# A change to a kernel

A Trainium2 kernel in Tile. Each change is traced through the code before it is run; then its result is given, and at the end why.

## The inputs

From the reference program:

~~~python
D_MODEL = 1024
BATCH = 1
SEQ = 256
DEPTH = 1
GLA_HEADS = 4
GLA_DK = 128
GLA_DV = 128
GLA_RANK = 16
GLA_TAU = 16.0
GLA_CHUNK = 16
DIL_PATTERNS = ((128, 1), (512, 4), (2048, 16))
DIL_GROUPS = 3
DIL_HEADS = 4
DIL_DH = 128
DIL_BLOCK = 128
N_GROUPS = 4
EXPERTS_PER_GROUP = 8
N_EXPERTS = N_GROUPS * EXPERTS_PER_GROUP
TOP_K = 2
D_EXPERT = 512
MOE_BLOCK = 128
EPS = 1e-6
GLA_QK_W = GLA_HEADS * GLA_DK
GLA_V_W = GLA_HEADS * GLA_DV
DIL_W = DIL_HEADS * DIL_DH
SPLIT_SIZES = (GLA_QK_W, GLA_QK_W, GLA_V_W, GLA_V_W, GLA_RANK) + (DIL_W,) * (3 * DIL_GROUPS)
IN_COLS = sum(SPLIT_SIZES)
SPLIT_POINTS = tuple(int(v) for v in np.cumsum(SPLIT_SIZES)[:-1])
ALIBI_SLOPES = tuple(2.0 ** (-8.0 * (i + 1) / (DIL_GROUPS * DIL_HEADS)) for i in range(DIL_GROUPS * DIL_HEADS))
DEPTH_2 = 2
HEAD_DIM = 64
A_HEADS = D_MODEL // 256
B_HEADS = D_MODEL // 256
C_HEADS = D_MODEL // 128
A_WIDTH = A_HEADS * HEAD_DIM
B_WIDTH = B_HEADS * HEAD_DIM
C_WIDTH = C_HEADS * HEAD_DIM
def setup_inputs(seed=0):
    out = dict(first_inputs(seed))
    for name, value in second_inputs(seed + 1).items():
        if name != "x":
            out[name + "_2"] = value
    return out
def setup_inputs(seed=0):
    import zlib
    import numpy as np
    out = dict(_drawn_inputs(seed))
    spreads = {}
    factors = {'dil_k_norm_g': 4.219,
     'b_branch_gate': 4.479,
     'b_router_group': 8.0,
     'rw_k_k_2': 4.023,
     'router_b_2': 2.765}
    for name, (base, spread) in spreads.items():
        noise = np.random.default_rng([zlib.crc32(name.encode()), seed]).standard_normal(out[name].shape)
        drawn = base * np.exp(spread * noise) if base else spread * noise
        out[name] = jnp.asarray(drawn.astype(out[name].dtype))
    for name, factor in factors.items():
        out[name] = (out[name] * factor).astype(out[name].dtype)
    return out
~~~

## The kernel

This version passes the check below. Parts that the changes do not touch are left out, as marked.

~~~python
import numpy as np
from collections import deque
from contextlib import ExitStack
import concourse.bass as bass
from concourse import mybir
F32 = mybir.dt.float32
F32R = mybir.dt.float32r
I32 = mybir.dt.int32
U32 = mybir.dt.uint32
AF = mybir.ActivationFunctionType
ALU = mybir.AluOpType
AX = mybir.AxisListType
PSUM = bass.MemoryType.PSUM
D, S = 1024, 256
# ... lines 15 to 28 left out
def _consts():
# ... lines 30 to 32 left out
    cst = {}
    cst["ident"] = (r == c).astype(f)
    cst["ones"] = np.ones((128, 128), f)
    cst["bones"] = (r // 64 == c // 64).astype(f)
    c0, cst = cst, {}
# ... lines 38 to 44 left out
    for t in range(2):
        m = []
        for window, d in DIL:
# ... lines 48 to 50 left out
            m.append(np.where(ok, -dist.astype(f), f(NEG)))
# ... lines 52 to 61 left out
    c1, cst = cst, {}
# ... lines 63 to 96 left out
def prep(I):
    I = {k: np.asarray(v) for k, v in I.items()}
# ... lines 99 to 107 left out
    pv["glag"] = _fm(I["gla_out_norm_g"])
# ... lines 109 to 144 left out
    for l in range(2):
# ... lines 146 to 150 left out
        wz.append(np.stack([_kt(w[:, idx], 8) for idx in (
            rb + b(512), rb + 512 + b(512), np.concatenate([kc, vc, ks, kw]), q)]))
        wz5.append(_kt(w[:, np.concatenate([vs, vw, cb + 1280 + b(24)])], 8))
        wz6.append(_kt(w[:, np.concatenate([256 + b(256), b(256)])], 8))
        cw = [I[n][l].reshape(2, 16, 64, 128).transpose(0, 2, 1, 3).reshape(128, 2048)
              for n in ("nsa_kc_w1_2", "nsa_vc_w1_2")]
        wc.append(np.concatenate(cw, 1))
        rows_of = {"a": b(256), "b": 256 + b(256), "c": 512 + qperm}
        w = I["w_out_2"][l][np.concatenate([rows_of[m][128 * j:128 * j + 128] for m, j in MIXED])]
        wo.append(np.stack([_kt(w[c:c + 512], 4) for c in (0, 512)]))
        w = I["ple_gate_w_2"][l]
        wpg.append(np.stack([_kt(w[:, c:c + 512], 8) for c in (0, 512)]))
        wpp.append(_kt(I["ple_proj_w_2"][l], 2))
# ... lines 164 to 168 left out
        sm2.append(a)
# ... lines 170 to 184 left out
class Bank:
    def __init__(self, k, t):
        self.k, self.t, self.q = k, t, set()
    def mm(self, out, lhsT, rhs, q=(0, 4), stop=True, **kw):
        qs = set(range(*q))
        new = not (qs & self.q)
        assert new or qs <= self.q
        self.q |= qs
        return self.k.nc.tensor.matmul(out, lhsT, rhs, start=new, stop=stop, skip_group_check=True, **kw)
    def tr(self, out, in_, ident):
        return self.k.nc.tensor.transpose(out, in_, ident)
class Stream:
    def __init__(self, k, plan, base):
        self.k, self.plan, self.i, self.issued, self.tiles = k, plan, 0, 0, []
        self.pools, self.free, self.phase, self.last = [base], [RING], None, None
    def widen(self, pool, n, phase):
        self.pools.append(pool)
        self.free.append(n)
# ... lines 203 to 208 left out
    def fill(self):
        while self.issued < len(self.plan):
# ... lines 211 to 218 left out
            self.tiles.append((j, t))
# ... lines 220 to 225 left out
        self.tiles[self.i] = None
        self.i += 1
        return t
class Kern:
# ... lines 230 to 233 left out
        self.squares, self.coming, self.sums, self.todo = deque(), deque(), None, None
    def bank(self):
        return Bank(self, self.psum.tile([128, 512], F32, name="ps"))
    def act(self, out, in_, func, **kw):
        sc = self.nc.scalar
        if func in (AF.Ln, AF.Exp):
            if self.actset != "le":
                with self.after(self.lastact):
                    sc.preload_act_table_set("natural_log_exp_and_others")
                self.actset = "le"
            r = sc.activation(out, in_, func, **kw)
            self.lastle = (self.nc.cur_bb, r)
            return r
        if func in (AF.Square, AF.Copy, AF.Abs):
            return sc.activation(out, in_, func, **kw)
        self.actset = None
        r = sc.activation(out, in_, func, **kw)
        self.lastact = (self.nc.cur_bb, r)
        return r
# ... lines 253 to 256 left out
    def cp(self, out, in_):
        self.nc.scalar.copy(out, in_)
    def vec(self, name, j=0):
        o, n = self.off["pv"][name]
        return self.pv[:, o + j:o + j + 1]
    def cst(self, name):
        which = next(w for w in ("c0", "c1", "c2") if name in self.off[w])
        o, n = self.off[which][name]
        return getattr(self, which)[:, o:o + n]
    def rstd(self, src, n, scale, eps, floor=None, out=None):
        nc = self.nc
        y = self.tmp.tile([128, 512], F32, name="rsy")[:, :n] if out is None else out
        t = self.tmp.tile([128, 512], F32, name="rst", bufs=1)[:, :n]
        if floor is not None:
            nc.vector.tensor_scalar(src, src, floor, None, op0=ALU.max)
        self.act(y, src, AF.Ln, scale=scale, bias=self.eps[eps])
        self.act(y, y, AF.Exp, scale=-0.5)
        nc.vector.tensor_scalar(src, src, scale, eps, op0=ALU.mult, op1=ALU.add)
        nc.vector.scalar_tensor_tensor(t, y, -0.5, y, op0=ALU.mult, op1=ALU.mult)
        nc.vector.tensor_mul(t, t, src)
        nc.vector.scalar_tensor_tensor(y, t, 1.5, y, op0=ALU.add, op1=ALU.mult)
        return y
# ... lines 279 to 281 left out
    def changed(self, x, k, n=2, late=False):
        if late:
            self.coming.append([3, x, k, n])
        else:
            self.square(x, k, n)
        if self.gain:
            for i in range(k, k + n):
                g, hi = self.vec(self.gain, i), self.raw[0][:, i]
                self.act(hi, x[:, i], AF.Copy, scale=g)
                self.nc.vector.scalar_tensor_tensor(self.raw[1][:, i], x[:, i], g, hi.bitcast(F32), op0=ALU.mult, op1=ALU.subtract)
    def square(self, x, k, n):
        sq = self.tmp.tile([128, 2, S], F32, name="mt")[:, :n]
        r = self.act(sq, x[:, k:k + n], AF.Square)
        if self.ends and self.actset is None:
            self.lastact = (self.nc.cur_bb, r)
        self.squares.append((sq, x, k))
        if self.ends and k < 6:
            for i in range(k, k + n):
                self.act(x[:, i], x[:, i], AF.Copy, scale=self.vec("g_final", i))
# ... lines 301 to 308 left out
    def add_squares(self):
        (sq, x, k), ones = self.squares.popleft(), self.cst("ones")
# ... lines 311 to 313 left out
        for i in range(sq.shape[1]):
            if not self.routed:
                b.mm(b.t[:, :S], ones, sq[:, i])
                continue
            o, n = self.off["sm1"][self.routed[0]][0], self.routed[1]
            for t in range(2):
                ts = slice(128 * t, 128 * t + 128)
                b.mm(b.t[:, t:t + 1], sq[:, i, ts], ones[:, 0:1])
# ... lines 322 to 328 left out
        b, self.sums = self.sums, None
# ... lines 330 to 332 left out
    def factors(self, pool, more=None):
        self.row, self.col = pool.tile([128, S], F32, name="row"), pool.tile([128, 2], F32, name="col")
        self.have = False
        def todo():
            self.rstd(self.sum_squares(), S, 1.0 / D, 1e-6, out=self.row)
# ... lines 338 to 340 left out
            for t in range(2):
                b.tr(b.t[:, 128 * t:128 * t + 128], self.row[:, 128 * t:128 * t + 128], self.cst("ident"))
# ... lines 343 to 362 left out
    def beside(self, gen, late=False):
        self.bg.append(gen)
        if not late:
            self.step(self.bg.pop())
    def step(self, gen):
        try:
            next(gen)
            self.bg.append(gen)
# ... lines 371 to 384 left out
    def mm3(self, b, n, w, c, h, k):
        s, h0, h1 = slice(n * 128 - c, n * 128 - c + 128), h[0][:, k], h[1][:, k]
# ... lines 387 to 390 left out
    def dense_fm(self, h, evict, kc=8, ncol=512, stagger=False):
# ... lines 392 to 394 left out
        for k, c, wh, wl in self.weights(kc, ncol):
            if stagger and k >= kc // 2:
                late.append((k, c, (wh, wl)))
# ... lines 398 to 407 left out
    def dense_tm(self, h, evict, kc=8, ncol=512):
        hh, hl = h
        banks = [self.bank() for _ in range(2)]
        for k, c, wh, wl in self.weights(kc, ncol):
            for t in range(2):
                ts = slice(128 * t, 128 * t + 128)
# ... lines 414 to 428 left out
    def plan(self):
        A, p = self.A, []
        half = lambda ap: [ap[:, i * (ap.shape[-1] // 2):(i + 1) * (ap.shape[-1] // 2)] for i in range(2)]
        for ph in self.phases:
# ... lines 433 to 442 left out
            if ph == "ffn0":
                for j in range(11):
                    q.append(A["f13"][j])
                    if j and j % 2 == 0:
                        q.append(A["f2"][:, (j // 2 - 1) * 4096:(j // 2) * 4096])
                q.append(A["f2"][:, 20480:])
# ... lines 449 to 456 left out
    def run(self):
        tc, nc, A = self.tc, self.nc, self.A
        with ExitStack() as ctx:
# ... lines 460 to 462 left out
            self.tmp = pool("tmp", 2)
# ... lines 464 to 533 left out
    def prepare(self):
# ... lines 535 to 538 left out
        for w, g in (("wr", "n2g"), ("wr2", "g_ffn1")):
            o, n = self.off["sm1"][w]
            for k in range(8):
                c = self.sm1[:, o + k * (n // 8):o + (k + 1) * (n // 8)]
                nc.vector.tensor_scalar(c, c, self.vec(g, k), None, op0=ALU.mult)
            yield
        yield from self.rope()
    def block1(self, x, early):
        tc, nc = self.tc, self.nc
        with ExitStack() as late, ExitStack() as ctx:
            gates = late.enter_context(tc.tile_pool(reuse_waits="tile", name="b1g", bufs=1, side="right")).tile([128, 16, S], F32, name="gates")
            pool = ctx.enter_context(tc.tile_pool(reuse_waits="tile", name="b1", bufs=1))
            work = ctx.enter_context(tc.tile_pool(reuse_waits="tile", name="att", bufs=2))
# ... lines 552 to 557 left out
            def norm():
                for k in range(8):
                    t = self.tmp.tile([128, S], F32, name="sq")
                    nc.vector.scalar_tensor_tensor(t, x[:, k], self.vec("n1g", k), self.row, op0=ALU.mult, op1=ALU.mult)
# ... lines 562 to 565 left out
            oraw = pool.tile([128, 4, S], F32, name="oraw")
            self.gla(work, raw, h, a2, oraw, graw)
            self.beside(self.prepare(), late=True)
            self.dilated(work, h, oa)
            def finish():
                self.act(gates[:, 0:8], gates[:, 0:8], AF.Sigmoid)
                for c in (slice(0, 2), slice(2, 4)):
                    t = self.tmp.tile([128, 2, S], F32, name="mt")
                    with self.after(self.lastact):
                        self.act(t, graw[:, c], AF.Sigmoid)
                    nc.vector.tensor_mul(oraw[:, c], oraw[:, c], graw[:, c])
                    nc.vector.tensor_mul(oraw[:, c], oraw[:, c], t)
                    self.hilo(og[0][:, c], og[1][:, c], oraw[:, c])
                    yield
            for j in range(4):
                def ev(n, p, j=j):
                    for i in range(2):
                        m = 4 * j + n + i
                        if j < 2:
                            nc.vector.tensor_scalar(gates[:, m], p[:, i], self.vec("bbg", m), None, op0=ALU.add)
                        else:
                            self.act(gates[:, m], p[:, i], AF.Sigmoid, bias=self.vec("bbg", m))
# ... lines 588 to 599 left out
            def ev(n, p):
                t = self.tmp.tile([128, 2, S], F32, name="mt")
# ... lines 602 to 606 left out
    def gla(self, work, raw, h, a2, oraw, graw):
        nc = self.nc
        hh, hl = raw
        ident = self.cst("ident")
        la = work.tile([128, 2, 512], F32, name="la", bufs=1)
        gv = work.tile([128, 2, 512], F32, name="gv", bufs=1)
        gT, gm = self.cst("gT"), self.cst("gmask").bitcast(U32)[:, None, :].to_broadcast([128, 2, 128])
        sc = 128 ** -0.5
        att = [work.tile([128, 2, 128], F32, name=f"att{i}", bufs=1) for i in range(2)]
        for a in att:
            nc.gpsimd.memset(a, 0.0)
        def log_decay():
            o, n = self.off["sm1"]["lr"]
            lr = self.sm1[:, o:o + n].rearrange("p (k c) -> p k c", k=8)
            lrh = work.tile([128, 8, 16], F32R, name="lrh", bufs=1)
            lrl = work.tile([128, 8, 16], F32R, name="lrl", bufs=1)
            self.hilo(lrh, lrl, lr)
            ga = work.tile([17, S], F32, name="ga", bufs=1)
            nc.vector.memset(ga, 1.0)
            while not self.have:
                yield
            b = self.bank()
            for k in range(8):
                b.mm(b.t[:16, :S], lrh[:, k], hh[:, k], q=(0, 1))
                b.mm(b.t[:16, :S], lrh[:, k], hl[:, k], q=(0, 1))
                b.mm(b.t[:16, :S], lrl[:, k], hh[:, k], q=(0, 1))
            nc.vector.tensor_mul(ga[:16], b.t[:16, :S], self.row[:16])
            yield
            for t in range(2):
                b = self.bank()
                b.mm(b.t, ga[:, 128 * t:128 * t + 128], a2)
                ab = work.tile([128, 512], F32, name="ab")
                self.act(ab, b.t, AF.Abs)
                self.act(ab, ab, AF.Exp, scale=-1.0)
                self.act(ab, ab, AF.Ln, bias=1.0)
                nc.vector.scalar_tensor_tensor(la[:, t], b.t, 0.0, ab, op0=ALU.min, op1=ALU.subtract)
                nc.vector.tensor_scalar(la[:, t], la[:, t], 1.0 / 16.0, None, op0=ALU.mult)
            yield
        def before(hd):
            if not hd:
                yield from log_decay()
            hs = slice(hd * 128, hd * 128 + 128)
            e = [work.tile([128, S], F32, name=nm) for nm in ("eD", "eN", "eB")]
            es[hd] = e
            b = self.bank()
            v = b.t.rearrange("p (t a c) -> p t a c", t=2, a=2)
            for t in range(2):
                b.mm(b.t[:, 256 * t:256 * t + 256], la[:, t, hs], gT[:, :256])
            b.mm(v[:, 1, 1, 0:32], la[:, 0, hs], gT[:, 256:288])
            r2 = lambda a: a.rearrange("p (t c) -> p t c", t=2)
            self.act(r2(e[1]), v[:, :, 0], AF.Exp, scale=-1.0)
            self.act(r2(e[0]), v[:, :, 0], AF.Exp)
            self.act(r2(e[2]), v[:, :, 1], AF.Exp)
            yield
        def after(hd, kin, qin, qx, eB):
            hs = slice(hd * 128, hd * 128 + 128)
            b = self.bank()
            ktm = work.tile([128, 2, 128], F32, name="ktm")
            for t in range(2):
                b.tr(b.t[:, t * 128:t * 128 + 128], kin[:, t * 128:t * 128 + 128], ident)
            self.cp(ktm, b.t[:, :S].rearrange("p (t c) -> p t c", t=2))
            b = self.bank()
            for t in range(2):
                ts = slice(128 * t, 128 * t + 128)
                b.mm(b.t[:, ts], kin[:, ts], qin[:, ts])
# ... lines 672 to 707 stand in the diff
        self.dense_tm(raw, lambda t, p: self.act(gv[:, t], p, AF.Copy, scale=self.col[:, t:t + 1]))
        for hd in range(4):
            kin, qin, qx = [work.tile([128, S], F32, name=nm) for nm in ("kin", "qin", "qx")]
            def ev(n, p, now=pre):
                if n == 0:
                    self.finish(now)
                    eD, eN, eB = es[hd]
                    nc.vector.tensor_mul(kin, p[:, 0], eN)
                    nc.vector.scalar_tensor_tensor(qin, p[:, 1], sc, eD, op0=ALU.mult, op1=ALU.mult)
                    nc.vector.scalar_tensor_tensor(qx, p[:, 1], sc, eB, op0=ALU.mult, op1=ALU.mult)
                else:
                    self.cp(graw[:, hd], p[:, 0])
            if hd < 3:
                pre = before(hd + 1)
                self.beside(pre)
            self.dense_fm(h, ev, ncol=384)
            self.beside(after(hd, kin, qin, qx, es[hd][2]), late=True)
    def dilated(self, work, h, out):
        nc = self.nc
        ident = self.cst("ident")
        def norm(o, gain, n, p):
            m = p.shape[1]
            sq = self.tmp.tile([128, 512], F32, name="mt")[:, :m * S]
            self.act(sq, p.rearrange("p a s -> p (a s)"), AF.Square)
            yield
            b = self.bank()
            b.mm(b.t[:, :m * S], self.cst("ones"), sq)
            r = self.rstd(b.t[:, :m * S], m * S, 1.0 / 128, 1e-6)
            for i in range(m):
                nc.vector.scalar_tensor_tensor(o[:, n + i], p[:, i], gain(n + i),
                                               r[:, i * S:(i + 1) * S], op0=ALU.mult, op1=ALU.mult)
        def attend(hd, t, qk, v, deps):
            for d in deps:
                yield from d
            n = 128 * (t + 1)
            ts = slice(128 * t, 128 * t + 128)
            dm = self.cst(f"dm{t}")
            s = work.tile([128, 3, S], F32, name="s")
            for g in range(3):
                b = self.bank()
                b.mm(b.t[:, :n], qk[0][:, g, ts], qk[1][:, g, :n])
                nc.vector.scalar_tensor_tensor(s[:, g, :n], dm[:, g * n:(g + 1) * n], SLOPES[4 * g + hd],
                                               b.t[:, :n], op0=ALU.mult, op1=ALU.add)
            st = work.tile([128, 4], F32, name="st")
            nc.vector.tensor_reduce(st[:, 0:1], s[:, :, :n], axis=AX.XY, op=ALU.max, negate=True)
            self.act(s[:, :, :n], s[:, :, :n], AF.Exp, bias=st[:, 0:1], accum_out=st[:, 1:2])
            nc.vector.reciprocal(st[:, 2:3], st[:, 1:2])
            nc.vector.tensor_scalar(s[:, :, :n], s[:, :, :n], st[:, 2:3], None, op0=ALU.mult)
            for _ in range(3):
                yield
            nj = 3 * (t + 1)
            pt = work.tile([128, 6, 128], F32, name="pt")
            for j0 in range(0, nj, 4):
                b = self.bank()
                m = min(4, nj - j0)
                for j in range(j0, j0 + m):
                    g, jt = divmod(j, t + 1)
                    b.tr(b.t[:, (j - j0) * 128:(j - j0 + 1) * 128], s[:, g, jt * 128:jt * 128 + 128], ident)
                self.cp(pt[:, j0:j0 + m], b.t[:, :m * 128].rearrange("p (j c) -> p j c", j=m))
                yield
            o = self.bank()
            for j in range(nj):
                g, jt = divmod(j, t + 1)
                o.mm(o.t[:, :128], v[:, jt, g * 128:g * 128 + 128], pt[:, j])
            self.hilo(out[0][:, hd, ts], out[1][:, hd, ts], o.t[:, :128])
        gq = work.tile([128, 3], F32, name="gq", bufs=1)
        o = self.off["pv"]["dqg"][0]
        nc.vector.tensor_scalar(gq, self.pv[:, o:o + 3], 128 ** -0.5, None, op0=ALU.mult)
        gain = {"dqg": lambda j: gq[:, j:j + 1], "dkg": lambda j: self.vec("dkg", j)}
        for hd in range(4):
            qk, deps = [], []
            for nm in ("dqg", "dkg"):
                o = work.tile([128, 3, S], F32, name=nm)
                def ev(n, p):
                    deps.append(norm(o, gain[nm], n, p))
                    self.beside(deps[-1])
                self.dense_fm(h, ev, ncol=384)
                qk.append(o)
            v = work.tile([128, 2, 384], F32, name="dv")
            self.dense_tm(h, lambda t, p: self.cp(v[:, t], p), ncol=384)
            for t in range(2):
                self.beside(attend(hd, t, qk, v, deps), late=True)
# ... lines 790 to 807 left out
    def places(self, pool, oh1, oh2, n, beside, count=False):
        nc = self.nc
        At = pool.tile([128, 2, n], F32, name="At")
        ps = pool.tile([128, 2, n], F32, name="pos")
        added = nc.vector.tensor_add(At, oh1, oh2)
        b = self.bank()
        for t in range(2):
            o = b.t[:, n * t:n * t + n]
            b.mm(o, self.cst("triu"), At[:, t])
            if t:
                b.mm(o, self.cst("ones"), At[:, 0])
            if count:
                b.mm(b.t[:, 2 * n:3 * n], self.cst("ones"), At[:, t])
# ... lines 821 to 824 left out
        nc.vector.scalar_tensor_tensor(ps, pv, 1.0, At, op0=ALU.add, op1=ALU.mult)
        if count:
            return ps, b.t[:, 2 * n:3 * n].rearrange("p (c e) -> p c e", c=2)
        return ps
# ... lines 829 to 844 left out
    def overflow(self, pool, x, xs, rs, wo, fi, n, units, w13, w2, of13=None):
# ... lines 846 to 850 left out
        with tc.If(rv != 0, preferred_fallthrough_block=False):
            b = self.bank()
            for t in range(2):
                b.tr(b.t[:n, 128 * t:128 * t + 128], wo[:, t], self.cst("ident"))
# ... lines 855 to 857 left out
            for t in range(2):
                dg = self.tmp.tile([128, S], F32, name="sq")
                nc.vector.tensor_scalar(dg[:, :128], self.cst("ident"), rs[:, t:t + 1], None, op0=ALU.mult)
                b.mm(b.t[:, 128 * t:128 * t + 128], self.cst("ones"), dg[:, :128])
            for k in range(8):
                nc.vector.scalar_tensor_tensor(xs[:, k], x[:, k], self.vec(keep, k), b.t[:, :S], op0=ALU.mult, op1=ALU.mult)
            def first():
                nc.vector.tensor_scalar(ec[:, 0:1], ec[:, 0:1], 4.0, None, op0=ALU.add)
            def unit(i, e):
                nc.vector.scalar_tensor_tensor(ec[:, 1:2], ec[:, 0:1], float(e), self.cst("pidx")[:32],
                                               op0=ALU.add, op1=ALU.is_equal)
                sel = self.tmp.tile([128, 512], F32, name="rst", bufs=1)
                nc.vector.tensor_scalar(sel[:32, :128], self.cst("ones")[:32], ec[:, 1:2], None, op0=ALU.mult)
# ... lines 871 to 873 left out
                for k in range(8):
                    w = self.tmp.tile([128, 512], F32, name="rsy")
# ... lines 876 to 886 left out
                t = self.tmp.tile([128, 2, S], F32, name="mt")
                self.act(t, bg[0].t.rearrange("p (c s) -> p c s", c=2), AF.Silu)
                nc.vector.tensor_mul(t, t, bg[1].t.rearrange("p (c s) -> p c s", c=2))
                wb = self.tmp.tile([128, S], F32, name="sq")
# ... lines 891 to 893 left out
                for c in range(2):
                    for f in range(2):
                        w = self.tmp.tile([128, 512], F32, name="rsy")
# ... lines 897 to 905 left out
    def route_in(self, work, x, n, b0, htm=None):
        nc = self.nc
        rs = work.tile([128, 2], F32, name="rs")
        lg = work.tile([128, 2, n], F32, name="lg")
        if htm is None:
            htm = [work.tile([128, 2, 1024], F32R, name="htm" + c) for c in "hl"]
        b = self.sum_squares()
        nc.vector.tensor_copy(rs, self.rstd(b[:, :2], 2, 1.0 / D, 1e-6))
# ... lines 914 to 916 left out
        def split(k0, t):
            b = self.bank()
            for k in range(k0, k0 + 4):
                b.tr(b.t[:, (k - k0) * 128:(k - k0 + 1) * 128], x[:, k, 128 * t:128 * t + 128], self.cst("ident"))
# ... lines 921 to 926 left out
    def gathered(self, out, htm, P, g):
        nc, n = self.nc, P.shape[-1]
        for k in range(8):
# ... lines 930 to 933 left out
            for o, c in out:
                o, i = o[:, k], b.t[:, c:c + o.shape[-1]]
                if k % 2:
                    self.act(o, i, AF.Copy, scale=self.vec(g, k))
                else:
                    r = nc.vector.tensor_scalar(o, i, self.vec(g, k), None, op0=ALU.mult)
# ... lines 940 to 949 left out
    def over_flag(self, pool, Wt, ps, n, cap):
# ... lines 951 to 954 left out
        if isinstance(cap, int):
            nc.vector.tensor_scalar(wo, ps, float(cap), None, op0=ALU.is_gt)
        else:
            nc.vector.tensor_tensor(wo, ps, cap, op=ALU.is_gt)
# ... lines 959 to 961 left out
        b.mm(b.t[0:1, 0:1], cnt, self.cst("ones")[:, 0:1], q=(0, 1))
        nc.vector.tensor_scalar(fi, b.t[0:1, 0:1], 0.0, None, op0=ALU.is_gt)
        return wo, fi
    def moe1(self, x):
        tc, nc = self.tc, self.nc
        ident = self.cst("ident")
        with tc.tile_pool(reuse_waits="tile", name="m1", bufs=1) as pool:
# ... lines 969 to 978 left out
            ps = self.places(pool, oh1, oh2, 32, subs[:2])
# ... lines 980 to 982 left out
            def onehot(n):
                P = pool.tile([128, 2, S], F32R, name="P")
                for t in range(2):
                    nc.vector.tensor_tensor(v3(P[:, t]), bc(ps[:, t, 8 * n:8 * n + 8]), io(8), op=ALU.is_equal)
# ... lines 987 to 994 left out
            def rest():
# ... lines 996 to 1006 left out
                f["over"] = (("n2g", pw, lambda: self.finish(weighted(Wt))), rs) + self.over_flag(pool, Wt, ps, 32, CAP1)
                yield from weighted(Wt)
                f["pw"] = pw
            def weighted(Wt):
                for t in range(2):
                    for g0 in (0, 4):
                        Pw = self.tmp.tile([128, 512], F32, name="rsy")
                        nc.vector.tensor_tensor(v3(Pw), bc(ps[:, t, 4 * g0:4 * g0 + 16]), io(16), op=ALU.is_equal)
                        nc.vector.tensor_tensor(v3(Pw), v3(Pw), bc(Wt[:, t, 4 * g0:4 * g0 + 16]), op=ALU.mult)
                        b = self.bank()
                        for g in range(4):
                            b.tr(b.t[:, g * 128:g * 128 + 128], Pw[:, g * 128:g * 128 + 128], ident)
                        self.cp(pw[:, g0:g0 + 4, 128 * t:128 * t + 128], b.t.rearrange("p (g c) -> p g c", g=4))
# ... lines 1020 to 1023 left out
    def experts1(self, x, pool, gather, rest, rsl, f, subs):
        tc, nc = self.tc, self.nc
        ident = self.cst("ident")
# ... lines 1027 to 1034 left out
        one = lambda i: bass.ds(i, 1)
        with tc.tile_pool(reuse_waits="tile", name="m1e", bufs=1) as work:
# ... lines 1037 to 1040 left out
            for g in range(8):
# ... lines 1042 to 1047 left out
                for k in range(8):
# ... lines 1049 to 1053 left out
                    for a in range(2):
                        for e in range(4):
                            acc[a].mm(acc[a].t[32 * e:32 * e + 32], xg[:, k, 128 * (g % 2) + 32 * e:128 * (g % 2) + 32 * e + 32],
                                      w[e // 2][:, e % 2, a], q=(e, e + 1), tile_position=(0, 32 * e))
                    self.tick()
                sg = work.tile([128, 512], F32, name="sg", tag="sg")
                self.act(sg, acc[0].t, AF.Silu, scale=rsl[:, g:g + 1])
                nc.vector.scalar_tensor_tensor(sg, acc[1].t, rsl[:, g:g + 1], sg, op0=ALU.mult, op1=ALU.mult)
                b = self.bank()
                hT = work.tile([128, 4, 128], F32, name="hT", tag="hT")
                for k in range(4):
                    b.tr(b.t[:, k * 128:k * 128 + 128], sg[:, k * 128:k * 128 + 128], ident)
                self.cp(hT, b.t.rearrange("p (k c) -> p k c", k=4))
                acc = [self.bank() for _ in range(2)]
                for k in range(4):
                    w = [self.W.get().rearrange("p (e a c) -> p e a c", e=2, a=2) for _ in range(2)]
                    for a in range(2):
                        for e in range(4):
                            acc[a].mm(acc[a].t[32 * e:32 * e + 32], hT[:, k, 32 * e:32 * e + 32],
                                      w[e // 2][:, e % 2, a], q=(e, e + 1), tile_position=(0, 32 * e))
# ... lines 1074 to 1081 left out
                yb = [work.tile([128, 512], F32, name=f"y{t}", tag=t) for t in ("sg", "hT")]
                self.cp(yb[0], acc[0].t)
# ... lines 1084 to 1092 left out
    def rope(self):
        nc = self.nc
        pi = self.tmp.tile([128, S], I32, name="sq")
        pos = self.A["pos"]
        nc.gpsimd.dma_start(pi, bass.AP(tensor=pos.tensor, offset=pos.offset, ap=[[0, 128], [1, S]]))
        ang = self.tmp.tile([128, S], F32, name="sq")
# ... lines 1099 to 1105 left out
        for i, sh in enumerate((0.25, 0.0)):
            n = self.tmp.tile([128, S], F32, name="mt")
# ... lines 1108 to 1118 left out
    def mix(self, l, x):
        tc, nc, A = self.tc, self.nc, self.A
        with tc.tile_pool(reuse_waits="tile", name="mix", bufs=1) as pool:
# ... lines 1122 to 1151 left out
            for half in range(2):
                for k, c, wh, wl in self.weights(4, 1024):
                    m, j = MIXED[4 * half + k]
                    self.until(lambda: (m, j) in f)
                    if half and k > 1:
                        late.append(((wh, wl), c, y[m], j))
# ... lines 1158 to 1181 left out
    def shifted(self, T, h):
# ... lines 1183 to 1187 left out
        for j in range(2):
            def ev(n, p):
                t = T(f"z{4 * j + n}", tag="v2", bufs=V2)
                q = self.tmp.tile([128, 2, S], F32, name="mt")
                self.scaled(q, p)
                for i in range(2):
                    m = 4 * j + n + i
                    self.act(t[:, i], q[:, i], AF.Copy, scale=omu[:, m:m + 1])
                    nc.vector.scalar_tensor_tensor(t[:, i, 1:], q[:, i, :S - 1], self.vec(mu, m), t[:, i, 1:],
                                                   op0=ALU.mult, op1=ALU.add)
                z.append(t)
            self.dense_fm(h, ev)
        return z
    def rwkv(self, T, z, w0, f, out):
        nc, l = self.nc, self.l
        ident, bones, ones = self.cst("ident"), self.cst("bones"), self.cst("ones")
        V = lambda n, j=0: self.vec(f"{n}{l}", j)
# ... lines 1205 to 1207 left out
        halves = [slice(0, 64), slice(64, 128)]
# ... lines 1209 to 1214 left out
        for t in range(2):
            b = self.bank()
            b.mm(b.t[:, :S], tw[:, 128 * t:128 * t + 128], wau[:64])
            b.mm(b.t[:, :S], ones[0:1, :], w0)
            self.act(lw[:, t], b.t[:, :S], AF.Sigmoid)
            cs = slice(128 * t, 128 * t + 128)
            b = self.bank()
            b.mm(b.t[:, :S], wau[64:128, cs], wg[64:128, 0], tile_position=(64, 0))
# ... lines 1223 to 1225 left out
        kk, k2, sq = V2t("kk"), V2t("k2"), V2t("ksq")
        for c in range(2):
            nc.vector.tensor_scalar(kk[:, c], k[:, c], V("rw_k_k", c), None, op0=ALU.mult)
        self.act(sq, kk, AF.Square)
# ... lines 1230 to 1233 left out
        b.mm(b.t, bones, sq)
        rs = self.rstd(b.t, 512, 1.0, 0.0, floor=1e-24)
# ... lines 1236 to 1241 left out
        for c in range(2):
# ... lines 1243 to 1248 left out
            self.act(en, bv[:, :, 0], AF.Exp, scale=-1.0)
            self.act(ei, bv[:, :, 0], AF.Exp)
            self.act(ee, bv[:, :, 1], AF.Exp)
            self.act(dec[:, c, :, 1], bv[:, :, 1, 0], AF.Exp, scale=-1.0)
# ... lines 1253 to 1258 left out
            ar.append(A_)
            bk.append(B_)
# ... lines 1261 to 1265 left out
        for t in range(2):
            for hd in range(4):
                c, hf = divmod(hd, 2)
                hs = halves[hf]
                b = self.bank()
                for i in range(2):
                    b.mm(b.t[:, 256 * i:256 * i + 256], bk[c][hs, t, i], ar[c][hs, t], tile_position=(64 * hf, 0))
                nc.vector.copy_predicated(four(sc[:, 4 * t + hd]), rm, b.t.rearrange("p (b a s) -> p b a s", b=2, a=2))
                if hd % 2:
# ... lines 1275 to 1278 left out
        for h, hs in enumerate(halves):
            nc.vector.tensor_tensor(MT[hs], sc[hs, :, 0, hs], bc8("lm1")[hs], op=ALU.mult)
        nc.vector.tensor_tensor(MT, bc8("eye"), MT, op=ALU.subtract)
        def quads(lhs, rhs):
            b = self.bank()
            for i in range(8):
                for h, hs in enumerate(halves):
                    b.mm(b.t[hs, 64 * i:64 * i + 64], lhs(hs, i), rhs(hs, i), q=(2 * h, 2 * h + 2), tile_position=(64 * h, 64 * h))
            return v8(b.t)
        at = lambda m: lambda hs, i: m[hs, i]
        LT = lambda hs, i: sc[hs, i, 0, hs]
        eye = self.cst("eye")
        yield
        self.cp(M, quads(at(MT), lambda hs, i: eye[hs]))
        vt, bt, bon = V2t("vt", (128, 2, 2, 128)), V2t("bt", (128, 2, 2, 128)), V2t("bon")
        for dst, src in ((vt, lambda c, i: tv(v[:, c])[:, i]), (bt, lambda c, i: bk[c][:, 0, i])):
            b = self.bank()
            for c in range(2):
                for i in range(2):
                    o = (2 * c + i) * 128
                    b.tr(b.t[:, o:o + 128], src(c, i), ident)
            self.cp(dst, b.t.rearrange("p (c i f) -> p c i f", c=2, i=2))
        yield
        for n in (2, 4, 8, 16, 32):
            p = quads(LT, at(M))
            nc.vector.tensor_tensor(X, p, bc8(f"lm{n}"), op=ALU.mult)
            if n == 2:
                for c in range(2):
                    b = self.bank()
                    b.mm(b.t[:, :S], gup[:, 128 * c:128 * c + 128], sgd)
                    self.cp(g[:, c], b.t[:, :S])
# ... lines 1310 to 1327 left out
        for t in range(2):
            R, U = [T(nm, (128, 4, 64)) for nm in ("R", "U")]
            hv = lambda hd: vt[:, hd // 2, t, 64 * (hd % 2):64 * (hd % 2) + 64]
            col = lambda b, hd: b.t[:, 64 * hd:64 * hd + 64]
            h4 = lambda ap: ap.rearrange("p (h v) -> p h v", h=4)
            b = self.bank()
            for hd in range(4):
                b.mm(col(b, hd), sc[:, 4 * t + hd, 2], hv(hd))
# ... lines 1336 to 1341 left out
            for hd in range(4):
                b.mm(col(b, hd)[:64], MT[:64, 4 * t + hd], R[:64, hd], q=(0, 2), tile_position=(0, 0))
# ... lines 1344 to 1346 left out
            for hd in range(4):
                b.mm(col(b, hd)[64:], sc[:64, 4 * t + hd, 0, 64:], U[:64, hd], q=(2, 4), tile_position=(0, 64))
# ... lines 1349 to 1351 left out
            for hd in range(4):
                b.mm(col(b, hd)[64:], MT[64:, 4 * t + hd], R[64:, hd], q=(2, 4), tile_position=(64, 64))
            nc.vector.tensor_copy(U[64:], h4(b.t[64:, :S]))
            yield
            if not t:
# ... lines 1357 to 1359 left out
                for c in range(2):
                    for hf, fs in enumerate(halves):
                        o = b.t[fs, 64 * c:64 * c + 64]
                        q = (2 * hf, 2 * hf + 2)
                        b.mm(o, bt[:, c, 0, fs], U[:, 2 * c + hf], q=q, tile_position=(0, 64 * hf))
                        b.mm(o, bt[:, c, 1, fs], hv(2 * c + hf), q=q, tile_position=(0, 64 * hf))
# ... lines 1366 to 1369 left out
            for c in range(2):
                cs = slice(128 * c, 128 * c + 128)
                for hf, fs in enumerate(halves):
                    hd = 2 * c + hf
                    q = (2 * hf, 2 * hf + 2)
                    b.mm(b.t[fs, cs], hv(hd), sc[:, 4 * t + hd, 3], q=q, tile_position=(0, 64 * hf))
                    b.mm(b.t[fs, cs], U[:, hd], sc[:, 4 * t + hd, 1], q=q, tile_position=(0, 64 * hf))
                if t:
                    b.mm(b.t[:, cs], st[:, c], ar[c][:, t, 1])
            self.cp(yT[:, :, 128 * t:128 * t + 128], b.t[:, :S].rearrange("p (c s) -> p c s", c=2))
# ... lines 1380 to 1384 left out
        sq = V2t("ksq")
        self.act(sq, yT, AF.Square)
        yield
        b = self.bank()
        b.mm(b.t, bones, sq)
        rs = self.rstd(b.t, 512, 1.0 / 64, 64e-5)
# ... lines 1391 to 1396 left out
    def nsa_in(self, T, h, f):
# ... lines 1398 to 1400 left out
        def rotate(dst, src):
# ... lines 1402 to 1404 left out
            t = self.tmp.tile([128, 2, S], F32, name="mt")
# ... lines 1406 to 1411 left out
        def keep(nm, rot):
            def ev(n, p):
                t = f[nm, n // 2] = V2t(f"{nm}{n}")
                self.scaled(t, p)
                if rot(n):
                    o = f[nm + "r", n // 2] = V2t(f"{nm}r{n}")
                    deps.append(rotate(o, t))
# ... lines 1419 to 1427 left out
        for i in range(2):
            w = self.W.get().rearrange("p (l c) -> p l c", l=16)
            b = self.bank()
            for lq in range(16):
                j = lq % 4
                lhs = X[i].rearrange("p g s -> p (g s)")[:, lq::16]
                b.mm(b.t[32 * j:32 * j + 32, :128], lhs, w[:, lq], q=(j, j + 1), tile_position=(0, 32 * j))
            c4.append(T(f"c4{i}", (128, 128)))
            self.cp(c4[i], b.t[:, :128])
            self.tick(self.rate)
        self.beside(self.compress(T, f, c4), late=True)
        vsw, gt = f["vsw"], f["gt"] = V2t("vsw", (128, 2, 256)), T("gt", (128, 2, 24))
        def ev_v(t, p):
            self.act(vsw[:, t], p[:, :256], AF.Copy, scale=self.col[:, t:t + 1])
            self.act(gt[:, t], p[:, 256:], AF.Exp, scale=neg[:, t:t + 1])
# ... lines 1443 to 1449 left out
    def gate_in(self, T, h, f):
# ... lines 1451 to 1453 left out
        for k, _, wh, wl in self.weights(8, 512):
            for n in range(2):
                s = slice(256 + 128 * n, 256 + 128 * n + 128)
                ts = slice(128 * n, 128 * n + 128)
# ... lines 1458 to 1462 left out
        for t in range(2):
            self.act(va[:, t], bv.t[:, S * t:S * t + S], AF.Gelu_apprx_tanh, scale=self.col[:, t:t + 1])
        self.scaled(u, bu.t.rearrange("p (n s) -> p n s", n=2))
        self.act(u, u, AF.Gelu_apprx_tanh)
    def gating(self, T, f, lng, bs, out):
# ... lines 1468 to 1479 left out
        sq = self.tmp.tile([128, 512], F32, name="mt")
        s8 = sq.rearrange("p (g d) -> p g d", d=64)
        self.act(s8, v8, AF.Square)
# ... lines 1483 to 1485 left out
        self.act(rs, rs, AF.Exp, scale=-0.5)
# ... lines 1487 to 1497 left out
        for c in range(2):
            b = self.bank()
            for t in range(2):
                for hf in range(2):
                    hd = 2 * c + hf
                    o = b.t[64 * hf:64 * hf + 64, 128 * t:128 * t + 128]
                    qd = (2 * hf, 2 * hf + 2)
                    b.mm(o, va[:, t, 64 * hd:64 * hd + 64], ws[:, hd], q=qd, tile_position=(0, 64 * hf))
                    b.mm(o, self.cst("ones")[0:1, :64], bs[:, 128 * hd:128 * hd + 128], q=qd, tile_position=(0, 64 * hf))
            t = self.tmp.tile([128, S], F32, name="sq")
# ... lines 1508 to 1511 left out
    def compress_in(self, f, X):
        nc = self.nc
        kc = f["k", 0]
        for i in range(2):
# ... lines 1516 to 1519 left out
            self.cp(X[i][0:64, 1], b.t[0:64, :S])
            self.cp(X[i][64:128, 0, 0:S - 16], b.t[64:128, 16:S])
            nc.vector.tensor_copy(X[i][:, :, S - 16:S], self.sm("cpos")[:, None, :].to_broadcast([128, 2, 16]))
            yield
    def compress(self, T, f, c4):
        nc = self.nc
        hid = []
        for i in range(2):
# ... lines 1528 to 1531 left out
            hid.append(T(f"hid{i}", (128, 2, 16)))
# ... lines 1533 to 1549 left out
    def compressed(self, T, t, f):
# ... lines 1551 to 1559 left out
        for g in range(2):
            hs = slice(64 * g, 64 * g + 64)
# ... lines 1562 to 1582 left out
    def attend(self, T, t, c, f, out):
# ... lines 1584 to 1587 left out
        gv = f["gt"][:, t].rearrange("p (g c b) -> p g c b", g=2, c=4)
        s = T("s", (128, 4, S), bufs=3)
        sv = s[:, :, :n]
        for g in range(2):
            hs = slice(64 * g, 64 * g + 64)
# ... lines 1593 to 1631 left out
    def ffn(self, x):
        tc, nc = self.tc, self.nc
        with tc.tile_pool(reuse_waits="tile", name="ffn", bufs=1) as pool, tc.tile_pool(name="ffnw", bufs=2) as work:
            h = self.factors(pool)
            acc, hid = [], []
            work.tile([128, 8], F32, name="pad", bufs=1)
# ... lines 1638 to 1667 left out
    def ple(self, l, x):
        tc, nc = self.tc, self.nc
        with tc.tile_pool(reuse_waits="tile", name="ple", bufs=1) as pool:
# ... lines 1671 to 1685 left out
    def moe2(self, x):
        tc, nc = self.tc, self.nc
        ident = self.cst("ident")
        E, B, R, L = 8, 4 * CAP2, 4 * CAP2 + 96, 4 * CAP2 + 384
# ... lines 1690 to 1693 left out
        with tc.tile_pool(reuse_waits="tile", name="m2", bufs=1) as pool:
# ... lines 1695 to 1719 left out
            with tc.tile_pool(reuse_waits="tile", name="m2r", bufs=1) as rt:
                rs, lg, htm, subs = self.route_in(rt, x, E, 36)
                oh1, oh2, v1, v2 = self.top2(rt, lg, E)
                ps, cnt = self.places(rt, oh1, oh2, E, subs[:2], True)
# ... lines 1724 to 1831 left out
            with tc.tile_pool(reuse_waits="tile", name="m2e", bufs=1) as work:
# ... lines 1833 to 1931 left out
~~~

## The check

Each version is built for the chip and then run in the instruction-level simulator with its race detector on. The run must end, and the outputs must be finite and agree with the reference within bounds. A version can fail by a data race, a semaphore race, a deadlock, NaN or inf, wrong values, a read of memory that it has not written, or a refusal by the build. The simulator fills memory that was never written with NaN and refuses most reads of bytes that still belong to an earlier tile. Tile gives a tile its slot at its first write; tiles of one tag take their slots in the order in which the code first writes them, while other ready work may be reordered; a deadlock over slots is found when the kernel is built.

## Change 1, to the kernel above

~~~diff
--- before.py
+++ after.py
@@ -672,36 +672,41 @@
             nc.vector.copy_predicated(att[hd % 2], gm, b.t[:, :S].rearrange("p (t c) -> p t c", t=2))
             yield
             Ts = []
-            for n in range(7):
-                t, c = divmod(n, 4)
-                ps = slice(32 * c, 32 * c + 32)
-                kv = self.bank()
-                kv.mm(kv.t[:, :128], ktm[ps, t], gv[ps, t, hs], tile_position=(32 * c, 0))
-                T = work.tile([128, 128], F32, name="T", bufs=7)
-                if n == 0:
-                    self.cp(T, kv.t[:, :128])
-                else:
-                    nc.vector.scalar_tensor_tensor(T, Ts[-1], eB[:, 32 * n + 15:32 * n + 16], kv.t[:, :128],
-                                                   op0=ALU.mult, op1=ALU.add)
-                Ts.append(T)
-                if n % 2:
-                    yield
-            yield
-            b = self.bank()
             for t in range(2):
-                b.mm(b.t[:, 128 * t:128 * t + 128], gv[:, t, hs], att[hd % 2][:, t])
-                for n in range(4 * t, 4 * t + 4):
+                kv = self.bank().t
+                for c in range(4 - t):
+                    ps = slice(32 * c, 32 * c + 32)
+                    Bank(self, kv).mm(kv[:, 128 * c:128 * c + 128], ktm[ps, t], gv[ps, t, hs], tile_position=(32 * c, 0))
+                for c in range(4 - t):
+                    n, p = 4 * t + c, kv[:, 128 * c:128 * c + 128]
+                    T = work.tile([128, 128], F32, name="T", bufs=7)
+                    if n == 0:
+                        self.cp(T, p)
+                    else:
+                        nc.vector.scalar_tensor_tensor(T, Ts[-1], eB[:, 32 * n + 15:32 * n + 16], p, op0=ALU.mult, op1=ALU.add)
+                    Ts.append(T)
+                yield
+            yield
+            b = self.bank()
+            for t in range(2):
+                o = b.t[:, 128 * t:128 * t + 128]
+                b.mm(o, att[hd % 2][:, t], gv[:, t, hs])
+                for c in range(4):
+                    n = 4 * t + c
                     if n:
-                        b.mm(b.t[:, 32 * n:32 * n + 32], Ts[n - 1], qx[:, 32 * n:32 * n + 32])
-            o = oraw[:, hd]
-            sq = self.tmp.tile([128, S], F32, name="sq")
-            self.cp(o, b.t[:, :S])
-            self.act(sq, b.t[:, :S], AF.Square)
-            yield
-            b = self.bank()
-            b.mm(b.t[:, :S], self.cst("ones"), sq)
-            r = self.rstd(b.t[:, :S], S, 1.0 / 128, 1e-6)
-            nc.vector.scalar_tensor_tensor(o, o, self.vec("glag"), r, op0=ALU.mult, op1=ALU.mult)
+                        b.mm(o[32 * c:32 * c + 32], qx[:, 32 * n:32 * n + 32], Ts[n - 1], q=(c, c + 1), tile_position=(0, 32 * c))
+            ot, ss = work.tile([128, 2, 128], F32, name="ot"), work.tile([128, 4], F32, name="ss")
+            for t in range(2):
+                sq = self.tmp.tile([128, S], F32, name="sq")
+                self.act(sq[:, :128], b.t[:, 128 * t:128 * t + 128], AF.Square, accum_out=ss[:, t:t + 1])
+            self.rstd(ss[:, 0:2], 2, 1.0 / 128, 1e-6, out=ss[:, 2:4])
+            for t in range(2):
+                nc.vector.tensor_scalar(ot[:, t], b.t[:, 128 * t:128 * t + 128], ss[:, 2 + t:3 + t], None, op0=ALU.mult)
+            yield
+            b = self.bank()
+            for t in range(2):
+                b.tr(b.t[:, 128 * t:128 * t + 128], ot[:, t], ident)
+            self.act(oraw[:, hd], b.t[:, :S], AF.Copy, scale=self.vec("glag"))
         es = {}
         pre = before(0)
         self.beside(pre)
~~~

### Trace

1. The diff, in order.
- State loop: the seven `kv` matmuls move from seven `self.bank()` tiles into one PSUM tile per `t`, at columns `128 * c`. Each goes through a fresh `Bank(self, kv)` with `tile_position=(32 * c, 0)`. The `T` chain (tag `T`, `bufs=7`) reads `p` from that tile. The yields move to one per `t`.
- Output matmuls: operands swap, so `o` holds tokens on partitions. The inter-chunk term writes `o[32 * c:32 * c + 32]` with `q=(c, c + 1)` and `tile_position=(0, 32 * c)`.
- Norm: new SBUF tiles `ot` [128, 2, 128] and `ss` [128, 4] in `work`. `Square` with `accum_out` replaces the ones-matmul, and `rstd` runs on SBUF with `out=ss[:, 2:4]`.
- Tail: a new bank, two transposes of `ot`, and a ScalarE `Copy` with scale `glag` into `oraw[:, hd]`.

2. Indices of the state loop. `t = 0` runs `c = 0..3`, giving `n = 0..3`. `t = 1` runs `c = 0..2`, giving `n = 4..6`. These are the pairs that `divmod(n, 4)` gave before. The `eB` column is `32 * n + 15`: 47 at `n = 1`, 143 at `n = 4`, 207 at `n = 6`, all below 256. Seven `T` tiles per head match `bufs=7`. The recurrence is unchanged.

3. Written-bits in `kv`. Does a later start spoil an earlier result? Each `Bank(self, kv)` has an empty `q`, so `new` is true and every matmul has `start=True`. The Trainium skill, PSUM — Partial Sum Buffer, states that a starting matmul clears bits over its bank and quadrants and leaves the data. Each 128-column block is written once and never accumulated into, so the values survive.

4. Bank use in `kv`. `self.bank().t` is a [128, 512] fp32 tile, 2048 bytes per partition, exactly one bank. The matmuls at `t = 0`:
- `c = 0`: operands on partitions 0-31, row tile 0, output partitions 0-127, bytes 0-511.
- `c = 1`: partitions 32-63, row tile 32, output partitions 0-127, bytes 512-1023.
- `c = 2`: row tile 64, bytes 1024-1535. `c = 3`: row tile 96, bytes 1536-2047.

`ktm[ps, t]` is [32, 128], so each output covers 128 partitions and all four quadrants. Four different row tiles write the same bank and the same quadrants.

5. Is anything placed between them? The loop `for c in range(4 - t)` holds only the matmul. The readers `self.cp(T, p)` and `scalar_tensor_tensor` were moved to a second loop, after all the writes. All four matmuls need only `ktm` (one `self.cp`) and `gv`, so all are ready together. Tile gives two TensorE instructions on one tile queue order only, with no semaphore. The Trainium skill, TensorE: Matmul & The Clock Gate, states that matmuls in distinct row groups run concurrently, starting about 4 ns apart. In-order start and end therefore do not separate them in time. The PSUM page named in step 3 states that different row tiles may not access one bank at the same time, that software must synchronise them, and that disjoint columns do not avoid the collision, which was raised at four or more fp32 columns per matmul. These have 128. The removed line `kv = self.bank()` inside the `n` loop gave each row tile its own live tile and so its own bank. That protection is gone and no wait replaces it. This is a bank conflict between unordered TensorE writes, first at head 0, `t = 0`, between `c = 0` and `c = 1`. It repeats at `t = 1` with three row tiles, and for every head.

6. Readers of `kv`. ScalarE reads columns 0-127 at `n = 0`, and VectorE reads columns 128-255 at `n = 1`. The VectorE instruction takes `Ts[-1]`, the output of that copy, so it waits for it. Each has one PSUM tensor input, `p`, which is legal.

7. The swapped product. Before, `gv.T @ att` gave [dv, token]. Now `att[:, t].T @ gv[:, t, hs]` gives [token, dv], with `att` holding keys on partitions, as `b.mm(b.t[:, ts], kin[:, ts], qin[:, ts])` builds it. The inter-chunk term is `qx[:, 32n:32n+32].T @ Ts[n - 1]`, shape [32, 128]. Token `32 * n` is row `32 * c` of tile `t`: `n = 1` goes to partitions 32-63 of `t = 0`, `n = 4` to 0-31 of `t = 1`, `n = 7` to 96-127 using `Ts[6]`. The column tile `32 * c` equals the output's start partition. The result is the transpose of the old one.

8. Written-bits in the output bank. The first `b.mm(o, ...)` starts with `q = {0,1,2,3}` and sets bits on columns 0-127. The `c = 1..3` matmuls have `qs <= self.q`, so the assert holds and they add without a start. At `t = 1` the `att` matmul has no start and finds columns 128-255 clear from the first start, so it overwrites, and `c = 0..3` add. All of these contract over 128 partitions at row position 0, and the narrow ones write different quadrants, so step 5's conflict does not recur here.

9. The norm. `accum_out=ss[:, t:t + 1]` sums squares along the free axis, now dv, which gives one value per token, as the ones-matmul over partitions did. `ss[:, 0:2]` is written by both `Square` calls before `rstd` reads it. In `rstd`, `Ln` writes `y = ss[:, 2:4]` before anything reads it, and `tensor_scalar(src, src, ...)` rewrites columns 0-1 in SBUF after `Ln` has read them. The scratch `rst` is sliced to two columns. `ss[:, 2 + t:3 + t]` is a per-partition scalar for token rows, which fits `ot[:, t]`. The VectorE reads of bank `b` depend on `rstd`, hence on both ScalarE reads.

10. Slots. Two `sq` tiles of tag `sq` in `tmp` (`bufs=2`) have no reader and are released after their write. `ot` costs 1024 bytes per slot and `ss` 16 bytes before padding, two slots each. The total cannot be formed, since the other allocations are left out. PSUM demand falls from seven banks to two in the state loop. The yields per head drop in that loop from three to two. The lines that drain `self.bg` and the depth of `self.psum` are left out.

11. The tail. The transposes return [dv, token] blocks to columns 0-127 and 128-255 in fp32. `glag` scales per partition, which is dv again. `oraw[:, hd]` is fully written by this one `Copy` before `finish` reads it, provided the generator has run out, and the tail has one yield after the output matmuls as before.

12. Weighing. The arithmetic, the indices, the written-bits and the first writes of `ss` and `ot` all close. Space is a small unresolved risk. The one fault the printed lines show is in step 5: up to four row-tile matmuls write one PSUM bank back to back with nothing but queue order between them, on every schedule. The forecast is a reported PSUM bank conflict at the first head's state loop, met before any output is compared.

Verdict before the run: it fails with a data race (chance of passing: 17 in 100).

### Result

The version failed with a data race.

~~~text
PsumBankConflict: PSUM bank conflict (core 0): PE WRITE(ps_534) and the earlier PE WRITE(ps_534) both use PSUM bank 1, partitions 0-31, and nothing orders them: the earlier instruction is PE instruction #197 and engine PE is only synchronized with PE instructions through #176. PSUM collision: two Tensor Engine matmuls from different row tiles (stationary operands at SBUF partitions 0 and 32, tiling mode 32x128) write the same PSUM bank quadrant (partitions 0-127 and 0-127) without ordering. The PE array runs different row tiles of one tiling mode concurrently; on trn2 this is NRT error 1004 (PSUM_COLLISION) at 4 or more fp32 columns per matmul and silently wrong sums at 1-2 columns.
Prior Instruction I-535 :  PE Matmult wait:S[Activation_49]>=62 out=[dt.float32@ps_534_set:[[512, 128], [1, 128]]] in=[dt.float32@gv_147_set:[[1024, 32], [1, 128]], dt.float32@ktm_500_set:[[256, 32], [1, 128]]] start_tensor_calc=True stop_tensor_calc=True tile_size=(32, 128) tile_position=(0, 0) 
Current Instruction I-536 :  PE Matmult out=[dt.float32@ps_534_set+128:[[512, 128], [1, 128]]] in=[dt.float32@gv_147_set+32768:[[1024, 32], [1, 128]], dt.float32@ktm_500_set+8192:[[256, 32], [1, 128]]] start_tensor_calc=True stop_tensor_calc=True tile_size=(32, 128) tile_position=(32, 0) 
~~~

## Trying a fix

Step 5 found this fault. PE #197 (I-535) and I-536 are the `c = 0` and `c = 1` matmuls into `ps_534`, row tiles 0 and 32, at column offsets 0 and 128. The repair gives each row tile its own bank, because `kv = self.bank().t` outside the `c` loop makes them share one.

~~~diff
--- before.py
+++ after.py
@@ -674,10 +674,9 @@
             Ts = []
             for t in range(2):
-                kv = self.bank().t
                 for c in range(4 - t):
                     ps = slice(32 * c, 32 * c + 32)
-                    Bank(self, kv).mm(kv[:, 128 * c:128 * c + 128], ktm[ps, t], gv[ps, t, hs], tile_position=(32 * c, 0))
-                for c in range(4 - t):
-                    n, p = 4 * t + c, kv[:, 128 * c:128 * c + 128]
+                    kv = self.bank()
+                    n, p = 4 * t + c, kv.t[:, :128]
+                    kv.mm(p, ktm[ps, t], gv[ps, t, hs], tile_position=(32 * c, 0))
                     T = work.tile([128, 128], F32, name="T", bufs=7)
                     if n == 0:
~~~

Each `kv` matmul now has its own live bank, as in the passing version, so row tiles 0 to 96 never write one bank unordered. Bank demand returns to seven per head, each bank freed by its `T` read. The swapped output matmuls all use row position 0 and their column tiles match their quadrants. The norm and transposes have not yet been compared with the reference; their arithmetic closes in the trace. Slot order around the fewer yields is a small remaining risk. Chance of passing: 88 in 100.

The patched version passed the check.

The run confirms that a bank for each row tile closes the conflict and that no second fault shows in the check; the patched version was not run on a chip. The patch cures the fault. A bank for each row tile is one repair and not the only one: a wait between writes of different row tiles to one bank would also order them. The patch gives up one part of the change, the packing of the state matmuls into one PSUM tile per `t`, and keeps one yield per `t`, the swapped product and the new norm.

## Why change 1 failed

The deciding rule is in the message and in the Trainium skill, PSUM — Partial Sum Buffer: different row tiles may not access one bank at once, and software must synchronise them.

What protected these lines before the change was `kv = self.bank()` inside the `n` loop: neighbouring matmuls wrote different banks, and a reused slot waited for the reader of the earlier tile.

A chip would be harmed: that page reports error 1004 at four or more fp32 columns per matmul (not run on a chip).

The trace in hindsight. Step 5 decided it, on the bank layout of step 4, and both hold.

Step 10 left space, the depth of `self.psum` and the draining of `self.bg` open, and step 11 rested on the generator running out. The simulator reached the matmuls of the failing version, so the build had found space there, and the patched version passed as well. It keeps the swapped product, `ss`, `ot` and the transposes, so these agreed with the reference within the bounds in the simulator. Step 3's claim that the values survive repeated starts in one bank was not run to a comparison, since the patched version no longer packs them.

To carry over. When a change packs several matmuls into one PSUM tile, compare their `tile_position` rows: different row tiles that write the same bank and quadrant with no wait between them can collide even at disjoint columns, because queue order on TensorE does not separate them.
